# A change to a kernel

A Trainium2 kernel in Tile for eight cores. Each change is traced through the code before it is run; then its result is given, and at the end why.

## The inputs

From the reference program:

~~~python
D_MODEL = 1024
BATCH = 1
SEQ = 512
DEPTH = 2
DEC_BATCH = 1
DEC_SEQ = 256
PAST_LEN = 128
N_META = 16
BLOCK = 128
WINDOW = 128
N_HEADS = 8
N_KV_HEADS = 2
GQA_GROUP = N_HEADS // N_KV_HEADS
HEAD_DIM = 64
Q_DIM = N_HEADS * HEAD_DIM
KV_DIM = N_KV_HEADS * HEAD_DIM
POOL_DIM = D_MODEL // 2
POOL_WINDOWS = (2, 4, 8, 16)
N_POOL_GROUPS = len(POOL_WINDOWS)
POOL_GROUP = POOL_DIM // N_POOL_GROUPS
IN_DIM = Q_DIM + 2 * KV_DIM + POOL_DIM
MIX_DIM = Q_DIM + POOL_DIM
N_FOURIER_GROUPS = 4
FOURIER_GROUP = D_MODEL // N_FOURIER_GROUPS
D_FF = 2816
N_EVEN = (DEPTH + 1) // 2
N_ODD = DEPTH // 2
EPS = 1e-6
NEG_INF = -1e30
kernel_name = "hybrid_bidir_swa_pool_fnet_encoder"
_drawn_inputs = setup_float32
def setup_float32(seed: int = 0) -> dict:
    key = jax.random.key(0)
    ks = jax.random.split(key, 20)
    f32 = jnp.float32
    def nrm(k, shape, scale):
        return jax.random.normal(k, shape, f32) * scale
    def gain(k, shape):
        return 1.0 + 0.02 * jax.random.normal(k, shape, f32)
    return {
        "x_prompt": nrm(ks[0], (BATCH, SEQ, D_MODEL), 1.0),
        "x_sample": nrm(ks[1], (DEC_BATCH, DEC_SEQ, D_MODEL), 1.0),
        "meta_tokens": nrm(ks[2], (N_META, D_MODEL), 1.0),
        "norm_ffn1": gain(ks[3], (DEPTH, D_MODEL)),
        "ffn1_w_gate": nrm(ks[4], (DEPTH, D_MODEL, D_FF), D_MODEL ** -0.5),
        "ffn1_w_up": nrm(ks[5], (DEPTH, D_MODEL, D_FF), D_MODEL ** -0.5),
        "ffn1_w_down": nrm(ks[6], (DEPTH, D_FF, D_MODEL), D_FF ** -0.5),
        "norm_mix": gain(ks[7], (DEPTH, D_MODEL)),
        "w_in_ap": nrm(ks[8], (N_EVEN, D_MODEL, IN_DIM), D_MODEL ** -0.5),
        "attn_sink": nrm(ks[9], (N_EVEN, N_HEADS), 0.5),
        "pool_w": nrm(ks[10], (N_EVEN, N_POOL_GROUPS, POOL_GROUP, POOL_GROUP), POOL_GROUP ** -0.5),
        "pool_scale": gain(ks[11], (N_EVEN, POOL_DIM)),
        "w_out_ap": nrm(ks[12], (N_EVEN, MIX_DIM, D_MODEL), MIX_DIM ** -0.5),
        "w_out_fourier": nrm(ks[13], (N_ODD, D_MODEL, D_MODEL), D_MODEL ** -0.5),
        "norm_ffn2": gain(ks[14], (DEPTH, D_MODEL)),
        "ffn2_w_gate": nrm(ks[15], (DEPTH, D_MODEL, D_FF), D_MODEL ** -0.5),
        "ffn2_w_up": nrm(ks[16], (DEPTH, D_MODEL, D_FF), D_MODEL ** -0.5),
        "ffn2_w_down": nrm(ks[17], (DEPTH, D_FF, D_MODEL), D_FF ** -0.5),
        "norm_final": gain(ks[18], (D_MODEL,)),
    }
def setup_float32(seed=0):
    import zlib
    import numpy as np
    out = dict(_drawn_inputs(seed))
    spreads = {}
    factors = {'norm_ffn1': 5.222,
     'norm_mix': 3.657,
     'attn_sink': 60.352,
     'pool_scale': 5.024,
     'norm_ffn2': 6.078,
     'norm_final': 8.391}
    for name, (base, spread) in spreads.items():
        noise = np.random.default_rng([zlib.crc32(name.encode()), seed]).standard_normal(out[name].shape)
        drawn = base * np.exp(spread * noise) if base else spread * noise
        out[name] = __import__('jax').numpy.asarray(drawn.astype(out[name].dtype))
    for name, factor in factors.items():
        out[name] = (out[name] * factor).astype(out[name].dtype)
    return out
def setup_inputs():
    return {k: jnp.asarray(v).astype(jnp.bfloat16) for k, v in setup_float32(0).items()}
~~~

## The kernel

This version passes the check below.

~~~python
import math
import ml_dtypes
import numpy as np
import concourse.bass as bass
import concourse.tile as tile
from concourse import mybir
BF = mybir.dt.bfloat16
F32 = mybir.dt.float32
I32 = mybir.dt.int32
AF = mybir.ActivationFunctionType
ALU = mybir.AluOpType
ALL = ("core_a", "core_b", "hbm")
GROUPS = [list(range(8))]
EPS = 1e-6
D = 1024
FF = 352
MT = [(0, 128), (128, 128), (256, 96)]
CH = [
    dict(name="P1", seq=0, pos=0, T=256, tiles=[(0, 128), (128, 128)]),
    dict(name="P2", seq=0, pos=256, T=272, tiles=[(0, 128), (128, 128), (256, 16)]),
    dict(name="S", seq=1, pos=0, T=272, tiles=[(0, 128), (128, 128), (256, 16)]),
]
SEQS = [528, 272]
SEQ_TILES = [[(128 * i, min(128, L - 128 * i)) for i in range((L + 127) // 128)] for L in SEQS]
def input_shard_spec():
    return {
        "ffn1_w_gate": (None, None, ALL),
        "ffn1_w_up": (None, None, ALL),
        "ffn1_w_down": (None, ALL, None),
        "ffn2_w_gate": (None, None, ALL),
        "ffn2_w_up": (None, None, ALL),
        "ffn2_w_down": (None, ALL, None),
        "norm_mix": (None, ALL),
        "norm_ffn2": (None, ALL),
        "norm_final": (ALL,),
        "attn_sink": (None, ALL),
        "pool_w": (None, ("core_a", "core_b"), "hbm", None),
        "pool_scale": (None, ("core_a", "core_b")),
        "w_out_fourier": (None, None, ALL),
    }
def _bf(a):
    return np.ascontiguousarray(np.asarray(a, dtype=np.float64).astype(np.float32).astype(ml_dtypes.bfloat16))
def _dft(n, rows, cols, scale, fn):
    k = (np.outer(rows, cols) % n).astype(np.float64)
    return fn(2 * np.pi * k / n) * scale
def _consts():
    c = {}
    c["ident"] = _bf(np.eye(128))
    p = np.arange(128)[:, None]
    col = np.arange(384)[None, :]
    dist = np.abs(p + 128 - col)
    c["ndist"] = _bf(np.where(dist <= 128, -dist.astype(np.float64), -1e36))
    c["slopes"] = np.ascontiguousarray(np.tile((2.0 ** -(np.arange(8) + 1.0))[:, None, None], (1, 128, 1)).astype(np.float32))
    fr = np.arange(256)
    cf = _dft(256, fr, fr, 1.0 / 16.0, np.cos).reshape(2, 128, 256)
    sf = _dft(256, fr, fr, 1.0 / 16.0, np.sin).reshape(2, 128, 256)
    c["dftf"] = _bf(np.stack([cf, sf]).transpose(2, 0, 1, 3))
    for s, L in enumerate(SEQS):
        nt = len(SEQ_TILES[s])
        t = np.zeros((128, nt, 2, L))
        for i, (o, n) in enumerate(SEQ_TILES[s]):
            t[:n, i, 0] = _dft(L, np.arange(o, o + n), np.arange(L), L ** -0.5, np.cos)
            t[:n, i, 1] = -_dft(L, np.arange(o, o + n), np.arange(L), L ** -0.5, np.sin)
        c["dftl%d" % s] = _bf(t)
    nt = sum(len(x) for x in SEQ_TILES)
    pb = np.zeros((8, 128, nt, 144))
    for r in range(8):
        w = (2, 4, 8, 16)[r // 2]
        j = 0
        for s, L in enumerate(SEQS):
            B = np.zeros((L, L))
            for t in range(L):
                lo, hi = max(t - w // 2, 0), min(t + w - w // 2, L)
                B[lo:hi, t] = 1.0 / (hi - lo)
                B[t, t] -= 1.0
            for o, n in SEQ_TILES[s]:
                for q in range(144):
                    t = o - 8 + q
                    if 0 <= t < L:
                        pb[r, :n, j, q] = B[o : o + n, t]
                j += 1
    c["poolb"] = _bf(pb)
    return c
def kernel(tc, ins, outs):
    nc = tc.nc
    cst = {k: nc.inline_tensor(v, name="kc_" + k) for k, v in _consts().items()}
    pools = []
    def pool(name, bufs, psum=False):
        cm = tc.psum_pool(name=name, bufs=bufs) if psum else tc.sbuf_pool(name=name, bufs=bufs)
        pools.append(cm)
        return cm.__enter__()
    P = pool("persist", 1)
    X = pool("xload", 3)
    W = pool("work", 3)
    W2 = pool("work2", 2)
    PG = pool("pg", 2, True)
    PD = pool("pd", 3, True)
    PM = pool("pm", 1, True)
    def dma(out, in_, eng=None):
        return (eng or nc.sync).dma_start(out=out, in_=in_)
    def load(name, shape, dt, src, eng=None, tag=None):
        t = P.tile(shape, dt, name=name, tag=tag, bufs=3) if tag else P.tile(shape, dt, name=name)
        dma(t[:], src, eng)
        return t
    def x_rows(ch, off, n):
        src = ins["x_prompt"] if ch["seq"] == 0 else ins["x_sample"]
        a = ch["pos"] + off
        parts = []
        if a < 16:
            parts.append((0, 16 - a, ins["meta_tokens"][a:16, :]))
            parts.append((16 - a, n - (16 - a), src[0, 0 : a + n - 16, :]))
        else:
            parts.append((0, n, src[0, a - 16 : a - 16 + n, :]))
        return parts
    xt = {}
    def load_x(ci):
        for ti, (o, n) in enumerate(CH[ci]["tiles"]):
            t = X.tile([128, D], BF, name="xt", tag="xt", bufs=5)
            for p0, pn, src in x_rows(CH[ci], o, n):
                dma(t[p0 : p0 + pn, :], src)
            xt[ci, ti] = t
    wg, wu, wd = {}, {}, {}
    def load_w(f, l, which):
        k = (f, l)
        if which == "g":
            wg[k] = load("wg%d%d" % k, [128, 8, FF], BF, ins["ffn%d_w_gate" % f][l].rearrange("(k p) f -> p k f", p=128), tag="wg")
        elif which == "u":
            wu[k] = load("wu%d%d" % k, [128, 8, FF], BF, ins["ffn%d_w_up" % f][l].rearrange("(k p) f -> p k f", p=128), tag="wu")
        else:
            t = P.tile([128, 3, D], BF, name="wd%d%d" % k, tag="wd", bufs=3)
            src = ins["ffn%d_w_down" % f][l]
            dma(t[:, 0:2, :], src[0:256, :].rearrange("(k p) f -> p k f", p=128))
            dma(t[0:96, 2, :], src[256:352, :])
            wd[k] = t
    ident = P.tile([128, 128], BF, name="ident")
    grow = P.tile([16, 128], BF, name="grow")
    gcol = P.tile([128, 16], F32, name="gcol")
    grow1 = P.tile([1, 128], BF, name="grow1")
    gcol1 = P.tile([128, 1], F32, name="gcol1")
    G_MIX, G_F2, G_FIN, G_PS = [8, 9], [10, 11], 12, 13
    load_x(0)
    dma(ident[:], cst["ident"][:, :])
    nc.gpsimd.memset(grow[:], 0.0)
    nc.gpsimd.dma_start(out=grow[0:8, :], in_=ins["norm_ffn1"][0].rearrange("(k p) -> k p", p=128))
    nc.gpsimd.dma_start(out=grow[8:10, :], in_=ins["norm_mix"][:, :])
    nc.gpsimd.dma_start(out=grow[10:12, :], in_=ins["norm_ffn2"][:, :])
    nc.gpsimd.dma_start(out=grow[12:13, :], in_=ins["norm_final"][:].rearrange("(o p) -> o p", o=1))
    nc.gpsimd.dma_start(out=grow[13:14, :], in_=ins["pool_scale"][:, :])
    load_w(1, 0, "g")
    load_w(1, 0, "u")
    load_w(1, 0, "d")
    load_x(1)
    load_x(2)
    pid_s = nc.sync.partition_id()
    pid_p = nc.tensor.partition_id()
    ones = P.tile([128, 1], BF, name="ones")
    nc.vector.memset(ones[:], 1.0)
    ones8 = P.tile([8, 1], BF, name="ones8")
    nc.vector.memset(ones8[:], 1.0 / D)
    hb = [P.tile([128, 8, c["T"]], BF, name="hb" + c["name"]) for c in CH]
    own = [P.tile([128, c["T"]], BF, name="own" + c["name"]) for c in CH]
    row = [P.tile([1, c["T"]], BF, name="row" + c["name"]) for c in CH]
    rows = [P.tile([8, c["T"]], BF, name="rows" + c["name"]) for c in CH]
    send = [P.tile([128, 8, c["T"]], BF, name="send" + c["name"]) for c in CH]
    recv = [P.tile([128, 8, c["T"]], BF, name="recv" + c["name"]) for c in CH]
    h = [P.tile([128, c["T"]], F32, name="h" + c["name"]) for c in CH]
    rbc = [None] * 3
    rtok = [None] * 3
    def newton(v, out, n, tag):
        sh = W2.tile([128, n], I32, name="nsh", tag="nsh" + tag)
        nc.vector.tensor_single_scalar(sh[:], v[:].bitcast(I32), 1, op=ALU.logical_shift_right)
        y = W2.tile([128, n], F32, name="ny", tag="ny" + tag)
        nc.vector.tensor_scalar(y[:].bitcast(I32), sh[:], -1.0, float(0x5F3759DF), op0=ALU.mult, op1=ALU.add)
        for it in range(2):
            a = W2.tile([128, n], F32, name="na", tag="na" + tag)
            nc.vector.tensor_tensor(a[:], y[:], y[:], op=ALU.mult)
            b = W2.tile([128, n], F32, name="nb", tag="nb" + tag)
            nc.vector.scalar_tensor_tensor(b[:], in0=a[:], scalar=-0.5, in1=v[:], op0=ALU.mult, op1=ALU.mult)
            if it == 1:
                y2 = out
            else:
                y2 = W2.tile([128, n], F32, name="ny2", tag="ny2" + tag)
            nc.vector.scalar_tensor_tensor(y2[:], in0=b[:], scalar=1.5, in1=y[:], op0=ALU.add, op1=ALU.mult)
            y = y2
        return out
    def prep_gains():
        ps = PM.tile([128, 16], BF, name="psg0", tag="pm")
        nc.tensor.transpose(ps[:], grow[:], ident[:16, :16])
        nc.vector.tensor_copy(gcol[:], ps[:])
    def pro_stats(ci):
        ch = CH[ci]
        nt = len(ch["tiles"])
        v = W.tile([128, 3], F32, name="v", tag="v")
        nc.vector.memset(v[:], 1.0)
        ss = W.tile([128, 3], F32, name="ss0", tag="ss0")
        for ti, (o, n) in enumerate(ch["tiles"]):
            x = xt[ci, ti]
            junk = W2.tile([128, D], BF, name="junk", tag="junk")
            if ci == 0 and ti == 1:
                nc.vector.tensor_tensor_reduce(junk[:n, :], x[:n, :], x[:n, :], 1.0, 0.0, ALU.mult, ALU.add, ss[:n, ti : ti + 1])
            else:
                nc.scalar.activation(junk[:n, :], x[:n, :], AF.Square, accum_out=ss[:n, ti : ti + 1])
        full = sum(1 for _, n in ch["tiles"] if n == 128)
        nc.vector.tensor_scalar(v[:, :full], ss[:, :full], 1.0 / D, EPS, op0=ALU.mult, op1=ALU.add)
        if full < nt:
            n = ch["tiles"][-1][1]
            nc.vector.tensor_scalar(v[:n, full:nt], ss[:n, full:nt], 1.0 / D, EPS, op0=ALU.mult, op1=ALU.add)
        finish_stats(ci, v)
    def pro_transpose(ci):
        ch = CH[ci]
        for ti, (o, n) in enumerate(ch["tiles"]):
            x = xt[ci, ti]
            ps = PD.tile([128, 8, 128], BF, name="pst", tag="pd")
            for k in range(8):
                nc.tensor.transpose(ps[:, k, :n], x[:n, 128 * k : 128 * k + 128], ident[:n, :n])
            ka = 5
            nc.vector.tensor_tensor(hb[ci][:, 0:ka, o : o + n], ps[:, 0:ka, :n], gcol[:, 0:ka].unsqueeze(2).broadcast_to([128, ka, n]), op=ALU.mult)
            for k in range(ka, 8):
                nc.scalar.activation(hb[ci][:, k, o : o + n], ps[:, k, :n], AF.Copy, scale=gcol[:, k : k + 1])
    def pro_resid(ci):
        ch = CH[ci]
        ps2 = PM.tile([128, 512], BF, name="pst2", tag="pm")
        for ti, (o, n) in enumerate(ch["tiles"]):
            nc.tensor.transpose(ps2[:, o : o + n], xt[ci, ti][:n, bass.ds(pid_p * 128, 128)], ident[:n, :n])
        nc.scalar.copy(h[ci][:], ps2[:, : ch["T"]])
    def exchange_rs(ci):
        with tc.collective(replica_groups=GROUPS, shared_outs=[recv[ci][:]], sems=1, stream="c%d" % ci) as cc:
            inc = cc.remote_dma_broadcast_einops(recv[ci][:], send[ci][:], remote_sem=cc.sems[0], rearrange="R p S f -> S p R f")
            cc.wait_inc(cc.sems[0], inc, acquire=[recv[ci][:]])
    def exchange_ag(ci):
        with tc.collective(replica_groups=GROUPS, shared_outs=[hb[ci][:], rows[ci][:]], sems=2, stream="c%d" % ci) as cc:
            inc = cc.remote_dma_broadcast_einops(hb[ci][:], own[ci][:], remote_sem=cc.sems[0], repeat="R p f -> S p R f")
            inc2 = cc.remote_dma_broadcast_einops(rows[ci][:], row[ci][:], remote_sem=cc.sems[1], repeat="R p f -> S (R p) f")
            cc.wait_inc(cc.sems[0], inc, acquire=[hb[ci][:]])
            cc.wait_inc(cc.sems[1], inc2, acquire=[rows[ci][:]])
    def publish1(ci, gain):
        T = CH[ci]["T"]
        sq = W.tile([128, 272], BF, name="sq", tag="sq")
        nc.scalar.activation(sq[:, :T], h[ci][:], AF.Square)
        nc.vector.tensor_scalar(own[ci][:], h[ci][:], gain, None, op0=ALU.mult)
        return sq
    def publish2(ci, sq):
        T = CH[ci]["T"]
        ps = PM.tile([1, 512], F32, name="pss", tag="pm")
        nc.tensor.matmul(ps[:, :T], ones[:], sq[:, :T], start=True, stop=True)
        nc.scalar.copy(row[ci][:], ps[:, :T])
        exchange_ag(ci)
    def finish_stats(ci, v):
        r = W.tile([128, 3], F32, name="rt", tag="rt%d" % ci, bufs=2)
        newton(v, r, 3, "n")
        rh = W.tile([128, 3], BF, name="rh", tag="rh%d" % ci, bufs=2)
        nc.vector.tensor_copy(rh[:], r[:])
        rl = W.tile([128, 3], BF, name="rl", tag="rl%d" % ci, bufs=2)
        nc.vector.tensor_tensor(rl[:], r[:], rh[:], op=ALU.subtract)
        rtok[ci] = (r, rh, rl)
    def norm_stats(ci):
        ch = CH[ci]
        nt = len(ch["tiles"])
        v = W.tile([128, 3], F32, name="v", tag="v")
        nc.vector.memset(v[:], 1.0)
        ps = PM.tile([128, 4], F32, name="psr", tag="pm")
        for i, (o, n) in enumerate(ch["tiles"]):
            nc.tensor.matmul(ps[:n, i : i + 1], rows[ci][:, o : o + n], ones8[:], start=True, stop=True)
        full = sum(1 for _, n in ch["tiles"] if n == 128)
        nc.vector.tensor_scalar(v[:, :full], ps[:, :full], EPS, None, op0=ALU.add)
        if full < nt:
            n = ch["tiles"][-1][1]
            nc.vector.tensor_scalar(v[:n, full:nt], ps[:n, full:nt], EPS, None, op0=ALU.add)
        finish_stats(ci, v)
    def norm_bc(ci):
        ch = CH[ci]
        _, rh, rl = rtok[ci]
        pb = PM.tile([128, 512], F32, name="prb", tag="pm")
        for i, (o, n) in enumerate(ch["tiles"]):
            for j, t in enumerate((rh, rl)):
                nc.tensor.matmul(pb[:, o : o + n], t[:n, i : i + 1].broadcast_to([n, 128]), ident[:n, :n], start=j == 0, stop=j == 1)
        b = W.tile([128, 272], F32, name="rb", tag="rb%d" % ci, bufs=1)
        nc.scalar.copy(b[:, : ch["T"]], pb[:, : ch["T"]])
        rbc[ci] = b
    def ffn(ci, f, l, first=False, hooks={}):
        T = CH[ci]["T"]
        key = (f, l)
        act = W2.tile([128, 3, 272], BF, name="act", tag="act")
        pgs, pus = {}, {}
        def hook(n):
            for fn in hooks.get(n, ()):
                fn()
        def gate(mi):
            m0, mn = MT[mi]
            pgs[mi] = pg = PG.tile([128, 512], F32, name="psg", tag="g")
            for k in range(8):
                nc.tensor.matmul(pg[:mn, :T], wg[key][:, k, m0 : m0 + mn], hb[ci][:, k, :], start=k == 0, stop=k == 7)
        def up(mi):
            m0, mn = MT[mi]
            pus[mi] = pu = PG.tile([128, 512], F32, name="psu", tag="u")
            for k in range(8):
                nc.tensor.matmul(pu[:mn, :T], wu[key][:, k, m0 : m0 + mn], hb[ci][:, k, :], start=k == 0, stop=k == 7)
        def elem(mi):
            m0, mn = MT[mi]
            s = W.tile([128, 272], F32, name="sg", tag="sg")
            t = W.tile([128, 272], F32, name="tg", tag="tg")
            nc.vector.tensor_tensor(t[:mn, :T], pgs[mi][:mn, :T], rbc[ci][:mn, :T], op=ALU.mult)
            nc.scalar.activation(s[:mn, :T], t[:mn, :T], AF.Silu)
            nc.vector.tensor_tensor(act[:mn, mi, :T], pus[mi][:mn, :T], s[:mn, :T], op=ALU.mult)
        gate(0)
        if first:
            gate(1)
            norm_bc(ci)
            up(0)
            elem(0)
        else:
            norm_stats(ci)
            up(0)
            gate(1)
            norm_bc(ci)
            elem(0)
        hook("m0")
        up(1)
        elem(1)
        hook("m1")
        gate(2)
        up(2)
        elem(2)
        hook("m2")
        for m in range(8):
            pd = PD.tile([128, 512], F32, name="psd", tag="pd")
            for ki, (k0, kn) in enumerate(MT):
                nc.tensor.matmul(pd[:, :T], wd[key][:kn, ki, 128 * m : 128 * m + 128], act[:kn, ki, :T], start=ki == 0, stop=ki == 2)
            if m in (4, 6, 7):
                nc.vector.tensor_copy(send[ci][:, m, :], pd[:, :T])
            else:
                nc.scalar.copy(send[ci][:, m, :], pd[:, :T])
            hook("d%d" % m)
        exchange_rs(ci)
        hook("end")
    def reduce_add(ci, kind):
        T = CH[ci]["T"]
        a = W2.tile([128, 4, 272], BF, name="ra", tag="ra", bufs=1)
        nc.vector.tensor_tensor(a[:, :, :T], recv[ci][:, 0:4, :], recv[ci][:, 4:8, :], op=ALU.add)
        b = W2.tile([128, 2, 272], F32, name="rb2", tag="rb2", bufs=1)
        nc.vector.tensor_tensor(b[:, :, :T], a[:, 0:2, :T], a[:, 2:4, :T], op=ALU.add)
        c = W2.tile([128, 272], F32, name="rc", tag="rc", bufs=1)
        nc.vector.tensor_tensor(c[:, :T], b[:, 0, :T], b[:, 1, :T], op=ALU.add)
        if kind == "ffn":
            d = W2.tile([128, 272], F32, name="rd", tag="rd", bufs=1)
            nc.vector.scalar_tensor_tensor(d[:, :T], in0=c[:, :T], scalar=0.5, in1=rbc[ci][:, :T], op0=ALU.mult, op1=ALU.mult)
            nc.vector.tensor_tensor(h[ci][:], h[ci][:], d[:, :T], op=ALU.add)
        else:
            nc.vector.tensor_tensor(h[ci][:], h[ci][:], c[:, :T], op=ALU.add)
    w_in = P.tile([128, 8, 256], BF, name="w_in")
    w_loc = P.tile([128, D], BF, name="w_loc")
    w_pg = P.tile([128, D], BF, name="w_pg")
    wpl = P.tile([64, 128], BF, name="wpl")
    negd = P.tile([128, 384], BF, name="negd")
    bias = P.tile([128, 384], F32, name="abias")
    slp1 = P.tile([128, 1], F32, name="slp1")
    sinkb = P.tile([128, 1], BF, name="sinkb")
    sink = P.tile([128, 1], F32, name="sink")
    poolb = P.tile([128, 8, 144], BF, name="poolb")
    sbufs = [P.tile([128, 385], F32, name="s_%d" % i) for i in range(3)]
    def load_mixer():
        wi = ins["w_in_ap"][0]
        offs = [pid_s * 64, (pid_s // 4) * 64 + 512, (pid_s // 4) * 64 + 640, pid_s * 64 + 768]
        for q in range(4):
            dma(w_in[:, :, 64 * q : 64 * q + 64], wi[:, bass.ds(offs[q], 64)].rearrange("(k p) f -> p k f", p=128))
        wo = ins["w_out_ap"][0]
        dma(w_loc[0:64, :], wo[bass.ds(pid_s * 64, 64), :])
        dma(w_pg[:], wo[bass.ds((pid_s // 2) * 128 + 512, 128), :])
        dma(wpl[:], ins["pool_w"][0, 0])
        dma(negd[:], cst["ndist"][:, :])
        dma(slp1[:], cst["slopes"][bass.ds(pid_s, 1), :, :].rearrange("o p q -> (o p) q"))
        dma(grow1[:], ins["norm_ffn1"][1:2, bass.ds(pid_s * 128, 128)])
        dma(sinkb[:], ins["attn_sink"][0:1, 0:1].broadcast_to([128, 1]))
        dma(poolb[:], cst["poolb"][bass.ds(pid_s, 1), :, :, :].rearrange("o p t q -> (o p) t q"))
    def prep_mixer():
        pg1 = PM.tile([128, 2], BF, name="pg1", tag="pm")
        nc.tensor.transpose(pg1[:, 0:1], grow1[:], ident[:1, :1])
        nc.vector.tensor_copy(gcol1[:], pg1[:, 0:1])
        nc.vector.tensor_scalar(bias[:], negd[:], slp1[:], None, op0=ALU.mult)
        nc.vector.tensor_copy(sink[:], sinkb[:])
        for s in sbufs:
            nc.vector.tensor_copy(s[:, 384:385], sinkb[:])
        pt = PM.tile([128, 128], BF, name="wplT", tag="pm")
        nc.tensor.transpose(pt[:, :64], wpl[:], ident[:64, :64])
        wplT = P.tile([128, 64], BF, name="wplT")
        nc.scalar.activation(wplT[:], pt[:, :64], AF.Copy, scale=gcol[:, G_PS : G_PS + 1])
        for hf in range(2):
            pw = PD.tile([128, 512], F32, name="pwc", tag="pd")
            nc.tensor.matmul(pw[64:128, :], wplT[:], w_pg[:, 512 * hf : 512 * hf + 512], start=True, stop=True)
            nc.scalar.copy(w_loc[64:128, 512 * hf : 512 * hf + 512], pw[64:128, :])
    qT = [P.tile([64, L], BF, name="qT%d" % s) for s, L in enumerate(SEQS)]
    kT = [P.tile([64, L], BF, name="kT%d" % s) for s, L in enumerate(SEQS)]
    vu = [[P.tile([128, 128], BF, name="vu%d_%d" % (s, i)) for i in range(len(SEQ_TILES[s]))] for s in range(2)]
    mixT = [P.tile([128, L], BF, name="mixT%d" % s) for s, L in enumerate(SEQS)]
    def in_proj(ci, hooks={}):
        ch = CH[ci]
        T, s, pos = ch["T"], ch["seq"], ch["pos"]
        def vproj(i):
            o, n = ch["tiles"][i]
            pv = PG.tile([128, 512], F32, name="pvu", tag="u")
            for k in range(8):
                nc.tensor.matmul(pv[:n, :128], hb[ci][:, k, o : o + n], w_in[:, k, 128:256], start=k == 0, stop=k == 7)
            nc.scalar.activation(vu[s][(pos + o) // 128][:n, :], pv[:n, :128], AF.Copy, scale=rtok[ci][0][:n, i : i + 1])
        pq = PG.tile([128, 512], F32, name="pqk", tag="g")
        for k in range(8):
            nc.tensor.matmul(pq[:, :T], w_in[:, k, 0:128], hb[ci][:, k, :], start=k == 0, stop=k == 7)
        norm_stats(ci)
        vproj(0)
        vproj(1)
        norm_bc(ci)
        nc.vector.scalar_tensor_tensor(qT[s][:, pos : pos + T], in0=pq[0:64, :T], scalar=0.125, in1=rbc[ci][0:64, :T], op0=ALU.mult, op1=ALU.mult)
        nc.vector.tensor_tensor(kT[s][:, pos : pos + T], pq[64:128, :T], rbc[ci][64:128, :T], op=ALU.mult)
        if len(ch["tiles"]) > 2:
            vproj(2)
    class Attn:
        def __init__(self, s, i):
            self.s, self.i = s, i
            L = SEQS[s]
            self.q0, self.qn = SEQ_TILES[s][i]
            self.k0, self.k1 = max(0, self.q0 - 128), min(L, self.q0 + 256)
            self.kn = self.k1 - self.k0
            self.lo = 384 - self.kn
            self.kts = [j for j in range(len(SEQ_TILES[s])) if self.k0 <= SEQ_TILES[s][j][0] < self.k1]
        def score(self, sb):
            s, qn, lo = self.s, self.qn, self.lo
            c0 = self.k0 - (self.q0 - 128)
            ps = PG.tile([128, 512], F32, name="pqk2", tag="g")
            nc.tensor.matmul(ps[:qn, : self.kn], qT[s][:, self.q0 : self.q0 + qn], kT[s][:, self.k0 : self.k1], start=True, stop=True)
            m = W.tile([128, 1], F32, name="am", tag="am")
            nc.vector.tensor_tensor_reduce(sb[:qn, lo:384], ps[:qn, : self.kn], bias[:qn, c0 : c0 + self.kn], 1.0, sink[:qn, :], ALU.add, ALU.max, m[:qn, :])
            nm = W.tile([128, 1], F32, name="anm", tag="anm")
            nc.vector.tensor_scalar(nm[:qn, :], m[:qn, :], -1.0, None, op0=ALU.mult)
            self.pe = W.tile([128, 385], BF, name="ape", tag="ape")
            self.den = W.tile([128, 1], F32, name="aden", tag="aden")
            nc.scalar.activation(self.pe[:qn, lo:385], sb[:qn, lo:385], AF.Exp, bias=nm[:qn, :], accum_out=self.den[:qn, :])
        def normalize(self):
            qn, lo = self.qn, self.lo
            rec = W.tile([128, 1], F32, name="arec", tag="arec")
            nc.vector.reciprocal(rec[:qn, :], self.den[:qn, :])
            self.pn = W.tile([128, 384], BF, name="apn", tag="apn")
            nc.vector.tensor_scalar(self.pn[:qn, lo:384], self.pe[:qn, lo:384], rec[:qn, :], None, op0=ALU.mult)
        def flip(self):
            s, qn = self.s, self.qn
            pt = PD.tile([128, 3, 128], BF, name="apt", tag="pd")
            self.pT = W.tile([128, 3, 128], BF, name="apT", tag="apT")
            for a, j in enumerate(self.kts):
                ko, kk = SEQ_TILES[s][j]
                c = self.lo + ko - self.k0
                nc.tensor.transpose(pt[:kk, a, :qn], self.pn[:qn, c : c + kk], ident[:qn, :qn])
            nf = sum(1 for j in self.kts if SEQ_TILES[s][j][1] == 128)
            if nf:
                nc.scalar.copy(self.pT[:, :nf, :qn], pt[:, :nf, :qn])
            if nf < len(self.kts):
                kk = SEQ_TILES[s][self.kts[-1]][1]
                nc.vector.tensor_copy(self.pT[:kk, nf, :qn], pt[:kk, nf, :qn])
        def mix(self):
            s, i, qn, q0 = self.s, self.i, self.qn, self.q0
            po = PG.tile([128, 512], F32, name="apo", tag="u")
            base = 0 if s == 0 else len(SEQ_TILES[0])
            srcs = [(i, 8, 0, qn)]
            if i > 0:
                srcs.append((i - 1, 136, 0, min(8, qn)))
            if i + 1 < len(SEQ_TILES[s]):
                srcs.append((i + 1, 0, qn - 8, 8))
            for a, (j, b0, o0, w) in enumerate(srcs):
                kk = SEQ_TILES[s][j][1]
                nc.tensor.matmul(po[64:128, o0 : o0 + w], vu[s][j][:kk, 64:128], poolb[:kk, base + j, b0 : b0 + w], start=a == 0, stop=a == len(srcs) - 1)
            for a, j in enumerate(self.kts):
                kk = SEQ_TILES[s][j][1]
                nc.tensor.matmul(po[0:64, :qn], vu[s][j][:kk, 0:64], self.pT[:kk, a, :qn], start=a == 0, stop=a == len(self.kts) - 1)
            nc.vector.tensor_copy(mixT[s][:, q0 : q0 + qn], po[:, :qn])
    cnt = [0]
    def attention(jobs, after={}):
        ts = [Attn(s, i) for s, i in jobs]
        n = len(ts)
        for t in range(n + 2):
            if t < n:
                ts[t].score(sbufs[cnt[0] % 3])
                cnt[0] += 1
            if 0 <= t - 1 < n:
                ts[t - 1].normalize()
            if 0 <= t - 2 < n:
                ts[t - 2].mix()
                for fn in after.get(t - 2, ()):
                    fn()
            if 0 <= t - 1 < n:
                ts[t - 1].flip()
    def out_proj(ci):
        ch = CH[ci]
        T, s, pos = ch["T"], ch["seq"], ch["pos"]
        for m in range(8):
            pd = PD.tile([128, 512], F32, name="pso", tag="pd")
            nc.tensor.matmul(pd[:, :T], w_loc[:, 128 * m : 128 * m + 128], mixT[s][:, pos : pos + T], start=True, stop=True)
            if m % 2:
                nc.vector.tensor_copy(send[ci][:, m, :], pd[:, :T])
            else:
                nc.scalar.copy(send[ci][:, m, :], pd[:, :T])
        exchange_rs(ci)
    wf = P.tile([128, 8, 128], BF, name="wf")
    dftf = P.tile([128, 2, 2, 256], BF, name="dftf")
    dftl = [P.tile([128, len(SEQ_TILES[s]), 2, L], BF, name="dftl%d" % s) for s, L in enumerate(SEQS)]
    wcs = P.tile([128, 8, 256], BF, name="wcs")
    ftok = [[P.tile([128, 256], BF, name="ft%d_%d" % (s, i)) for i in range(len(SEQ_TILES[s]))] for s in range(2)]
    def load_fourier():
        dma(wf[:], ins["w_out_fourier"][0].rearrange("(k p) f -> p k f", p=128))
        dma(dftf[:], cst["dftf"][:, :, :, :])
        for s in range(2):
            dma(dftl[s][:], cst["dftl%d" % s][:, :, :, :])
    def prep_fourier():
        wv = wf[:].rearrange("p (g k) f -> p g k f", k=2)
        ov = wcs[:].rearrange("p (g m) f -> p g m f", m=2)
        for cs in range(2):
            for m in range(2):
                pw = PD.tile([128, 4, 128], F32, name="pwf", tag="pd")
                for k in range(2):
                    nc.tensor.matmul(pw[:], dftf[:, cs, k, 128 * m : 128 * m + 128], wv[:, :, k, :], start=k == 0, stop=k == 1)
                nc.scalar.copy(ov[:, :, m, 128 * cs : 128 * cs + 128], pw[:])
    def fourier1(ci):
        ch = CH[ci]
        s, pos = ch["seq"], ch["pos"]
        norm_stats(ci)
        for i, (o, n) in enumerate(ch["tiles"]):
            pf = PG.tile([128, 512], F32, name="pf1", tag="g" if i % 2 else "u")
            for k in range(8):
                nc.tensor.matmul(pf[:n, :256], hb[ci][:, k, o : o + n], wcs[:, k, :], start=k == 0, stop=k == 7)
            nc.scalar.activation(ftok[s][(pos + o) // 128][:n, :], pf[:n, :256], AF.Copy, scale=rtok[ci][0][:n, i : i + 1])
    def fourier2(ci):
        ch = CH[ci]
        T, s, pos = ch["T"], ch["seq"], ch["pos"]
        pf = PD.tile([128, 512], F32, name="pf2", tag="pd")
        nt = len(SEQ_TILES[s])
        for i, (o, n) in enumerate(SEQ_TILES[s]):
            for cs in range(2):
                nc.tensor.matmul(pf[:, :T], ftok[s][i][:n, 128 * cs : 128 * cs + 128], dftl[s][:n, i, cs, pos : pos + T], start=i == 0 and cs == 0, stop=i == nt - 1 and cs == 1)
        nc.vector.tensor_tensor(h[ci][:], h[ci][:], pf[:, :T], op=ALU.add)
    def final(ci):
        ch = CH[ci]
        norm_stats(ci)
        for i, (o, n) in enumerate(ch["tiles"]):
            ps = PD.tile([128, 8, 128], BF, name="psf", tag="pd")
            for k in range(8):
                nc.tensor.transpose(ps[:n, k, :], hb[ci][:, k, o : o + n], ident[:])
            ot = W2.tile([128, 8, 128], BF, name="ot", tag="ot")
            nc.vector.tensor_scalar(ot[:n, 0:4], ps[:n, 0:4], rtok[ci][0][:n, i : i + 1], None, op0=ALU.mult)
            nc.scalar.activation(ot[:n, 4:8], ps[:n, 4:8], AF.Copy, scale=rtok[ci][0][:n, i : i + 1])
            a = ch["pos"] + o
            skip = max(0, 16 - a)
            a0 = a + skip - 16
            dst = outs[ch["seq"]][0, a0 : a0 + n - skip, :]
            dma(dst, ot[skip:n].rearrange("p k f -> p (k f)"))
    def pub_hooks(ci, kind, gain):
        st = {}
        def a():
            reduce_add(ci, kind)
            st["sq"] = publish1(ci, gain)
        def b():
            publish2(ci, st["sq"])
        return a, b
    def col(i):
        return gcol[:, i : i + 1]
    def run():
        prep_gains()
        pro_stats(0)
        pro_transpose(0)
        ffn(0, 1, 0, first=True, hooks={"m0": [lambda: pro_resid(0)], "m1": [lambda: pro_stats(1), lambda: pro_transpose(1)], "d7": [lambda: pro_resid(1)]})
        load_mixer()
        for q in "gud":
            load_w(2, 0, q)
        a, b = pub_hooks(0, "ffn", col(G_MIX[0]))
        ffn(1, 1, 0, first=True, hooks={"m1": [lambda: pro_stats(2), lambda: pro_transpose(2)], "m2": [a], "d5": [b], "d7": [lambda: pro_resid(2)]})
        for q in "gud":
            load_w(1, 1, q)
        load_fourier()
        for q in "gud":
            load_w(2, 1, q)
        a, b = pub_hooks(1, "ffn", col(G_MIX[0]))
        ffn(2, 1, 0, first=True, hooks={"m0": [prep_mixer], "m2": [a], "d5": [b]})
        in_proj(0)
        in_proj(1)
        a, b = pub_hooks(2, "ffn", col(G_MIX[0]))
        attention([(0, 0), (0, 1), (0, 2), (0, 3), (0, 4)], {1: [lambda: out_proj(0), a, b], 4: [lambda: out_proj(1)]})
        prep_fourier()
        in_proj(2)
        a, b = pub_hooks(0, "mix", col(G_F2[0]))
        attention([(1, 0), (1, 1), (1, 2)], {0: [a, b], 2: [lambda: out_proj(2)]})
        a, b = pub_hooks(1, "mix", col(G_F2[0]))
        a()
        b()
        a, b = pub_hooks(2, "mix", col(G_F2[0]))
        ffn(0, 2, 0, hooks={"m2": [a], "d5": [b]})
        a, b = pub_hooks(0, "ffn", gcol1[:])
        ffn(1, 2, 0, hooks={"m2": [a], "d5": [b]})
        a, b = pub_hooks(1, "ffn", gcol1[:])
        ffn(2, 2, 0, hooks={"m2": [a], "d5": [b]})
        a, b = pub_hooks(2, "ffn", gcol1[:])
        ffn(0, 1, 1, hooks={"m2": [a], "d5": [b]})
        a, b = pub_hooks(0, "ffn", col(G_MIX[1]))
        ffn(1, 1, 1, hooks={"m2": [a], "d5": [b]})
        a, b = pub_hooks(1, "ffn", col(G_MIX[1]))
        ffn(2, 1, 1, hooks={"m2": [a], "d5": [b]})
        fourier1(0)
        fourier1(1)
        sq = []
        for c in range(2):
            fourier2(c)
            sq.append(publish1(c, col(G_F2[1])))
        for c in range(2):
            publish2(c, sq[c])
        a, b = pub_hooks(2, "ffn", col(G_MIX[1]))
        a()
        b()
        fourier1(2)
        fourier2(2)
        s2 = publish1(2, col(G_F2[1]))
        publish2(2, s2)
        ffn(0, 2, 1)
        a, b = pub_hooks(0, "ffn", col(G_FIN))
        ffn(1, 2, 1, hooks={"m2": [a], "d5": [b]})
        a, b = pub_hooks(1, "ffn", col(G_FIN))
        ffn(2, 2, 1, hooks={"m1": [lambda: final(0)], "m2": [a], "d5": [b]})
        a, b = pub_hooks(2, "ffn", col(G_FIN))
        final(1)
        a()
        b()
        final(2)
    ET = mybir.EngineType
    with tc.manual_schedule(engines={ET.PE, ET.Activation, ET.DVE}):
        run()
    for cm in reversed(pools):
        cm.__exit__(None, None, None)
~~~

## The check

Each version is built for the chip and then run in the instruction-level simulator with its race detector on. The run must end, and the outputs must be finite and agree with the reference within bounds. A version can fail by a data race, a semaphore race, a deadlock, NaN or inf, wrong values, a read of memory that it has not written, or a refusal by the build. The simulator fills memory that was never written with NaN and refuses most reads of bytes that still belong to an earlier tile. Tile gives a tile its slot at its first write; tiles of one tag take their slots in the order in which the code first writes them, while other ready work may be reordered; a deadlock over slots is found when the kernel is built.

## Change 1, to the kernel above

~~~diff
--- before.py
+++ after.py
@@ -133,23 +133,22 @@
             dma(t[0:96, 2, :], src[256:352, :])
             wd[k] = t
     ident = P.tile([128, 128], BF, name="ident")
-    grow = P.tile([16, 128], BF, name="grow")
+    grow = P.tile([14, 128], BF, name="grow")
     gcol = P.tile([128, 16], F32, name="gcol")
     grow1 = P.tile([1, 128], BF, name="grow1")
     gcol1 = P.tile([128, 1], F32, name="gcol1")
     G_MIX, G_F2, G_FIN, G_PS = [8, 9], [10, 11], 12, 13
     load_x(0)
     dma(ident[:], cst["ident"][:, :])
-    nc.gpsimd.memset(grow[:], 0.0)
-    nc.gpsimd.dma_start(out=grow[0:8, :], in_=ins["norm_ffn1"][0].rearrange("(k p) -> k p", p=128))
-    nc.gpsimd.dma_start(out=grow[8:10, :], in_=ins["norm_mix"][:, :])
-    nc.gpsimd.dma_start(out=grow[10:12, :], in_=ins["norm_ffn2"][:, :])
-    nc.gpsimd.dma_start(out=grow[12:13, :], in_=ins["norm_final"][:].rearrange("(o p) -> o p", o=1))
-    nc.gpsimd.dma_start(out=grow[13:14, :], in_=ins["pool_scale"][:, :])
+    dma(grow[0:8, :], ins["norm_ffn1"][0].rearrange("(k p) -> k p", p=128))
+    dma(grow[8:10, :], ins["norm_mix"][:, :])
+    dma(grow[10:12, :], ins["norm_ffn2"][:, :])
+    dma(grow[12:13, :], ins["norm_final"][:].rearrange("(o p) -> o p", o=1))
+    dma(grow[13:14, :], ins["pool_scale"][:, :])
     load_w(1, 0, "g")
     load_w(1, 0, "u")
+    load_x(1)
     load_w(1, 0, "d")
-    load_x(1)
     load_x(2)
     pid_s = nc.sync.partition_id()
     pid_p = nc.tensor.partition_id()
@@ -185,8 +184,8 @@
         return out
     def prep_gains():
         ps = PM.tile([128, 16], BF, name="psg0", tag="pm")
-        nc.tensor.transpose(ps[:], grow[:], ident[:16, :16])
-        nc.vector.tensor_copy(gcol[:], ps[:])
+        nc.tensor.transpose(ps[:, :14], grow[:], ident[:14, :14])
+        nc.vector.tensor_copy(gcol[:, :14], ps[:, :14])
     def pro_stats(ci):
         ch = CH[ci]
         nt = len(ch["tiles"])
@@ -277,11 +276,11 @@
         b = W.tile([128, 272], F32, name="rb", tag="rb%d" % ci, bufs=1)
         nc.scalar.copy(b[:, : ch["T"]], pb[:, : ch["T"]])
         rbc[ci] = b
-    def ffn(ci, f, l, first=False, hooks={}):
+    def ffn(ci, f, l, stats=False, hooks={}):
         T = CH[ci]["T"]
         key = (f, l)
         act = W2.tile([128, 3, 272], BF, name="act", tag="act")
-        pgs, pus = {}, {}
+        pgs, pus, pds = {}, {}, {}
         def hook(n):
             for fn in hooks.get(n, ()):
                 fn()
@@ -302,43 +301,63 @@
             nc.vector.tensor_tensor(t[:mn, :T], pgs[mi][:mn, :T], rbc[ci][:mn, :T], op=ALU.mult)
             nc.scalar.activation(s[:mn, :T], t[:mn, :T], AF.Silu)
             nc.vector.tensor_tensor(act[:mn, mi, :T], pus[mi][:mn, :T], s[:mn, :T], op=ALU.mult)
+        def down(m, k0, k1):
+            if k0 == 0:
+                pds[m] = PD.tile([128, 512], F32, name="psd", tag="pd")
+            for ki in range(k0, k1):
+                kn = MT[ki][1]
+                nc.tensor.matmul(pds[m][:, :T], wd[key][:kn, ki, 128 * m : 128 * m + 128], act[:kn, ki, :T], start=ki == 0, stop=ki == 2)
+        def evac(m):
+            if m in (2, 5):
+                nc.vector.tensor_copy(send[ci][:, m, :], pds[m][:, :T])
+            else:
+                nc.scalar.copy(send[ci][:, m, :], pds[m][:, :T])
         gate(0)
-        if first:
-            gate(1)
-            norm_bc(ci)
-            up(0)
-            elem(0)
-        else:
+        if stats:
             norm_stats(ci)
-            up(0)
+        hook("g0")
+        up(0)
+        if stats:
             gate(1)
             norm_bc(ci)
             elem(0)
+        else:
+            elem(0)
+            hook("u0")
+            gate(1)
         hook("m0")
         up(1)
+        hook("u1")
         elem(1)
         hook("m1")
         gate(2)
+        hook("g2")
         up(2)
         elem(2)
         hook("m2")
-        for m in range(8):
-            pd = PD.tile([128, 512], F32, name="psd", tag="pd")
-            for ki, (k0, kn) in enumerate(MT):
-                nc.tensor.matmul(pd[:, :T], wd[key][:kn, ki, 128 * m : 128 * m + 128], act[:kn, ki, :T], start=ki == 0, stop=ki == 2)
-            if m in (4, 6, 7):
-                nc.vector.tensor_copy(send[ci][:, m, :], pd[:, :T])
-            else:
-                nc.scalar.copy(send[ci][:, m, :], pd[:, :T])
+        for m in range(3):
+            down(m, 0, 2)
+        for m in range(3):
+            down(m, 2, 3)
+            evac(m)
+            hook("d%d" % m)
+        for m in range(3, 8):
+            down(m, 0, 3)
+            evac(m)
             hook("d%d" % m)
         exchange_rs(ci)
         hook("end")
-    def reduce_add(ci, kind):
+    half = {}
+    def reduce_a(ci):
         T = CH[ci]["T"]
         a = W2.tile([128, 4, 272], BF, name="ra", tag="ra", bufs=1)
         nc.vector.tensor_tensor(a[:, :, :T], recv[ci][:, 0:4, :], recv[ci][:, 4:8, :], op=ALU.add)
-        b = W2.tile([128, 2, 272], F32, name="rb2", tag="rb2", bufs=1)
+        b = W2.tile([128, 2, 272], BF, name="rb2", tag="rb2", bufs=1)
         nc.vector.tensor_tensor(b[:, :, :T], a[:, 0:2, :T], a[:, 2:4, :T], op=ALU.add)
+        half[ci] = b
+    def reduce_b(ci, kind):
+        T = CH[ci]["T"]
+        b = half[ci]
         c = W2.tile([128, 272], F32, name="rc", tag="rc", bufs=1)
         nc.vector.tensor_tensor(c[:, :T], b[:, 0, :T], b[:, 1, :T], op=ALU.add)
         if kind == "ffn":
@@ -392,7 +411,7 @@
     kT = [P.tile([64, L], BF, name="kT%d" % s) for s, L in enumerate(SEQS)]
     vu = [[P.tile([128, 128], BF, name="vu%d_%d" % (s, i)) for i in range(len(SEQ_TILES[s]))] for s in range(2)]
     mixT = [P.tile([128, L], BF, name="mixT%d" % s) for s, L in enumerate(SEQS)]
-    def in_proj(ci, hooks={}):
+    def in_proj(ci, stats=True):
         ch = CH[ci]
         T, s, pos = ch["T"], ch["seq"], ch["pos"]
         def vproj(i):
@@ -404,10 +423,12 @@
         pq = PG.tile([128, 512], F32, name="pqk", tag="g")
         for k in range(8):
             nc.tensor.matmul(pq[:, :T], w_in[:, k, 0:128], hb[ci][:, k, :], start=k == 0, stop=k == 7)
-        norm_stats(ci)
+        if stats:
+            norm_stats(ci)
         vproj(0)
         vproj(1)
-        norm_bc(ci)
+        if stats:
+            norm_bc(ci)
         nc.vector.scalar_tensor_tensor(qT[s][:, pos : pos + T], in0=pq[0:64, :T], scalar=0.125, in1=rbc[ci][0:64, :T], op0=ALU.mult, op1=ALU.mult)
         nc.vector.tensor_tensor(kT[s][:, pos : pos + T], pq[64:128, :T], rbc[ci][64:128, :T], op=ALU.mult)
         if len(ch["tiles"]) > 2:
@@ -470,10 +491,10 @@
                 nc.tensor.matmul(po[0:64, :qn], vu[s][j][:kk, 0:64], self.pT[:kk, a, :qn], start=a == 0, stop=a == len(self.kts) - 1)
             nc.vector.tensor_copy(mixT[s][:, q0 : q0 + qn], po[:, :qn])
     cnt = [0]
-    def attention(jobs, after={}):
+    def attention(jobs):
         ts = [Attn(s, i) for s, i in jobs]
         n = len(ts)
-        for t in range(n + 2):
+        def step(t):
             if t < n:
                 ts[t].score(sbufs[cnt[0] % 3])
                 cnt[0] += 1
@@ -481,10 +502,9 @@
                 ts[t - 1].normalize()
             if 0 <= t - 2 < n:
                 ts[t - 2].mix()
-                for fn in after.get(t - 2, ()):
-                    fn()
             if 0 <= t - 1 < n:
                 ts[t - 1].flip()
+        return [lambda t=t: step(t) for t in range(n + 2)]
     def out_proj(ci):
         ch = CH[ci]
         T, s, pos = ch["T"], ch["seq"], ch["pos"]
@@ -506,19 +526,18 @@
         dma(dftf[:], cst["dftf"][:, :, :, :])
         for s in range(2):
             dma(dftl[s][:], cst["dftl%d" % s][:, :, :, :])
-    def prep_fourier():
+    def prep_fourier(cs, m):
         wv = wf[:].rearrange("p (g k) f -> p g k f", k=2)
         ov = wcs[:].rearrange("p (g m) f -> p g m f", m=2)
-        for cs in range(2):
-            for m in range(2):
-                pw = PD.tile([128, 4, 128], F32, name="pwf", tag="pd")
-                for k in range(2):
-                    nc.tensor.matmul(pw[:], dftf[:, cs, k, 128 * m : 128 * m + 128], wv[:, :, k, :], start=k == 0, stop=k == 1)
-                nc.scalar.copy(ov[:, :, m, 128 * cs : 128 * cs + 128], pw[:])
-    def fourier1(ci):
+        pw = PD.tile([128, 4, 128], F32, name="pwf", tag="pd")
+        for k in range(2):
+            nc.tensor.matmul(pw[:], dftf[:, cs, k, 128 * m : 128 * m + 128], wv[:, :, k, :], start=k == 0, stop=k == 1)
+        nc.scalar.copy(ov[:, :, m, 128 * cs : 128 * cs + 128], pw[:])
+    def fourier1(ci, stats=True):
         ch = CH[ci]
         s, pos = ch["seq"], ch["pos"]
-        norm_stats(ci)
+        if stats:
+            norm_stats(ci)
         for i, (o, n) in enumerate(ch["tiles"]):
             pf = PG.tile([128, 512], F32, name="pf1", tag="g" if i % 2 else "u")
             for k in range(8):
@@ -533,95 +552,136 @@
             for cs in range(2):
                 nc.tensor.matmul(pf[:, :T], ftok[s][i][:n, 128 * cs : 128 * cs + 128], dftl[s][:n, i, cs, pos : pos + T], start=i == 0 and cs == 0, stop=i == nt - 1 and cs == 1)
         nc.vector.tensor_tensor(h[ci][:], h[ci][:], pf[:, :T], op=ALU.add)
-    def final(ci):
-        ch = CH[ci]
-        norm_stats(ci)
+    def final(ci, split=4, stats=True):
+        ch = CH[ci]
+        if stats:
+            norm_stats(ci)
         for i, (o, n) in enumerate(ch["tiles"]):
             ps = PD.tile([128, 8, 128], BF, name="psf", tag="pd")
             for k in range(8):
                 nc.tensor.transpose(ps[:n, k, :], hb[ci][:, k, o : o + n], ident[:])
             ot = W2.tile([128, 8, 128], BF, name="ot", tag="ot")
-            nc.vector.tensor_scalar(ot[:n, 0:4], ps[:n, 0:4], rtok[ci][0][:n, i : i + 1], None, op0=ALU.mult)
-            nc.scalar.activation(ot[:n, 4:8], ps[:n, 4:8], AF.Copy, scale=rtok[ci][0][:n, i : i + 1])
+            if split:
+                nc.vector.tensor_scalar(ot[:n, 0:split], ps[:n, 0:split], rtok[ci][0][:n, i : i + 1], None, op0=ALU.mult)
+            nc.scalar.activation(ot[:n, split:8], ps[:n, split:8], AF.Copy, scale=rtok[ci][0][:n, i : i + 1])
             a = ch["pos"] + o
             skip = max(0, 16 - a)
             a0 = a + skip - 16
             dst = outs[ch["seq"]][0, a0 : a0 + n - skip, :]
             dma(dst, ot[skip:n].rearrange("p k f -> p (k f)"))
-    def pub_hooks(ci, kind, gain):
+    def pub(ci, kind, gain):
         st = {}
-        def a():
-            reduce_add(ci, kind)
+        def b():
+            reduce_b(ci, kind)
+        def c():
             st["sq"] = publish1(ci, gain)
-        def b():
+        def d():
             publish2(ci, st["sq"])
-        return a, b
+        return (lambda: reduce_a(ci)), b, c, d
     def col(i):
         return gcol[:, i : i + 1]
+    def later(f, l, q):
+        def go():
+            k = (f, l)
+            d, t = {"g": (wg, "wg"), "u": (wu, "wu"), "d": (wd, "wd")}[q]
+            w = 3 if q == "d" else 8
+            tile_ = P.tile([128, w, D if q == "d" else FF], BF, name="%s%d%d" % (t, f, l), tag=t, bufs=3)
+            nc.vector.memset(tile_[0:1, 0, 0:1], 0.0)
+            if q == "d":
+                nc.vector.memset(tile_[0:1, 2, 0:1], 0.0)
+                src = ins["ffn%d_w_down" % f][l]
+                dma(tile_[:, 0:2, :], src[0:256, :].rearrange("(k p) f -> p k f", p=128))
+                dma(tile_[0:96, 2, :], src[256:352, :])
+            else:
+                src = ins["ffn%d_w_%s" % (f, "gate" if q == "g" else "up")][l]
+                dma(tile_[:], src.rearrange("(k p) f -> p k f", p=128))
+            d[k] = tile_
+        return go
+    def steady(prev, kind, gain, nxt, bc=True, load=(), extra={}):
+        hk = {}
+        if prev is not None:
+            a, b, c, d = pub(prev, kind, gain)
+            hk = {"u1": [a], "m1": [b], "m2": [c], "d1": [d]}
+        if nxt is not None:
+            hk["d4"] = [lambda: norm_stats(nxt)]
+            if bc:
+                hk["d7"] = [lambda: norm_bc(nxt)]
+        hk["m1"] = hk.get("m1", []) + list(load)
+        for k, v in extra.items():
+            hk[k] = hk.get(k, []) + v
+        return hk
     def run():
         prep_gains()
         pro_stats(0)
         pro_transpose(0)
-        ffn(0, 1, 0, first=True, hooks={"m0": [lambda: pro_resid(0)], "m1": [lambda: pro_stats(1), lambda: pro_transpose(1)], "d7": [lambda: pro_resid(1)]})
-        load_mixer()
-        for q in "gud":
-            load_w(2, 0, q)
-        a, b = pub_hooks(0, "ffn", col(G_MIX[0]))
-        ffn(1, 1, 0, first=True, hooks={"m1": [lambda: pro_stats(2), lambda: pro_transpose(2)], "m2": [a], "d5": [b], "d7": [lambda: pro_resid(2)]})
-        for q in "gud":
-            load_w(1, 1, q)
+        norm_bc(0)
+        ffn(0, 1, 0, hooks={"u0": [lambda: pro_resid(0)], "m1": [lambda: pro_stats(1), lambda: pro_transpose(1)], "m2": [lambda: pro_resid(1)], "d7": [lambda: norm_bc(1)]})
+        ffn(1, 1, 0, hooks=steady(0, "ffn", col(G_MIX[0]), None, load=[load_mixer], extra={"m0": [lambda: pro_stats(2)], "g2": [lambda: pro_transpose(2)], "d7": [lambda: norm_bc(2)]}))
+        ffn(2, 1, 0, hooks=steady(1, "ffn", col(G_MIX[0]), 0, load=[later(2, 0, "g"), later(2, 0, "u"), later(2, 0, "d")], extra={"m0": [prep_mixer], "d3": [lambda: pro_resid(2)]}))
+        in_proj(0, stats=False)
+        in_proj(1)
+        a, b, c, d = pub(2, "ffn", col(G_MIX[0]))
+        a0, b0, c0, d0 = pub(0, "mix", col(G_F2[0]))
+        st = attention([(0, i) for i in range(5)])
+        st[0]()
+        a()
+        st[1]()
+        b()
+        c()
+        st[2]()
+        d()
         load_fourier()
-        for q in "gud":
-            load_w(2, 1, q)
-        a, b = pub_hooks(1, "ffn", col(G_MIX[0]))
-        ffn(2, 1, 0, first=True, hooks={"m0": [prep_mixer], "m2": [a], "d5": [b]})
-        in_proj(0)
-        in_proj(1)
-        a, b = pub_hooks(2, "ffn", col(G_MIX[0]))
-        attention([(0, 0), (0, 1), (0, 2), (0, 3), (0, 4)], {1: [lambda: out_proj(0), a, b], 4: [lambda: out_proj(1)]})
-        prep_fourier()
+        st[3]()
+        out_proj(0)
+        st[4]()
+        st[5]()
+        a0()
+        b0()
+        c0()
+        st[6]()
+        d0()
+        out_proj(1)
         in_proj(2)
-        a, b = pub_hooks(0, "mix", col(G_F2[0]))
-        attention([(1, 0), (1, 1), (1, 2)], {0: [a, b], 2: [lambda: out_proj(2)]})
-        a, b = pub_hooks(1, "mix", col(G_F2[0]))
+        for cs in range(2):
+            for m in range(2):
+                prep_fourier(cs, m)
+        st = attention([(1, i) for i in range(3)])
+        a, b, c, d = pub(1, "mix", col(G_F2[0]))
+        st[0]()
+        ffn(0, 2, 0, stats=True, hooks={
+            "g0": [st[1]], "m0": [st[2]], "u1": [a], "m1": [b, c, st[3]], "g2": [d, st[4]],
+            "m2": [lambda: out_proj(2)], "d7": [lambda: norm_stats(1), lambda: norm_bc(1)]})
+        a, b, c, d = pub(2, "mix", col(G_F2[0]))
+        ffn(1, 2, 0, hooks=steady(0, "ffn", gcol1[:], 2, load=[later(1, 1, "g"), later(1, 1, "u")], extra={"g0": [a, b, c], "u0": [d]}))
+        ffn(2, 2, 0, hooks=steady(1, "ffn", gcol1[:], 0, load=[later(1, 1, "d")]))
+        ffn(0, 1, 1, hooks=steady(2, "ffn", gcol1[:], 1, load=[later(2, 1, "g")]))
+        ffn(1, 1, 1, hooks=steady(0, "ffn", col(G_MIX[1]), 2, load=[later(2, 1, "u")]))
+        ffn(2, 1, 1, hooks=steady(1, "ffn", col(G_MIX[1]), 0, bc=False, load=[later(2, 1, "d")]))
+        fourier1(0, stats=False)
+        fourier1(1)
+        a, b, c, d = pub(2, "ffn", col(G_MIX[1]))
         a()
         b()
-        a, b = pub_hooks(2, "mix", col(G_F2[0]))
-        ffn(0, 2, 0, hooks={"m2": [a], "d5": [b]})
-        a, b = pub_hooks(0, "ffn", gcol1[:])
-        ffn(1, 2, 0, hooks={"m2": [a], "d5": [b]})
-        a, b = pub_hooks(1, "ffn", gcol1[:])
-        ffn(2, 2, 0, hooks={"m2": [a], "d5": [b]})
-        a, b = pub_hooks(2, "ffn", gcol1[:])
-        ffn(0, 1, 1, hooks={"m2": [a], "d5": [b]})
-        a, b = pub_hooks(0, "ffn", col(G_MIX[1]))
-        ffn(1, 1, 1, hooks={"m2": [a], "d5": [b]})
-        a, b = pub_hooks(1, "ffn", col(G_MIX[1]))
-        ffn(2, 1, 1, hooks={"m2": [a], "d5": [b]})
-        fourier1(0)
-        fourier1(1)
-        sq = []
-        for c in range(2):
-            fourier2(c)
-            sq.append(publish1(c, col(G_F2[1])))
-        for c in range(2):
-            publish2(c, sq[c])
-        a, b = pub_hooks(2, "ffn", col(G_MIX[1]))
-        a()
-        b()
+        c()
+        fourier2(0)
+        s0 = publish1(0, col(G_F2[1]))
+        d()
+        fourier2(1)
+        s1 = publish1(1, col(G_F2[1]))
+        publish2(0, s0)
+        publish2(1, s1)
         fourier1(2)
         fourier2(2)
         s2 = publish1(2, col(G_F2[1]))
-        publish2(2, s2)
-        ffn(0, 2, 1)
-        a, b = pub_hooks(0, "ffn", col(G_FIN))
-        ffn(1, 2, 1, hooks={"m2": [a], "d5": [b]})
-        a, b = pub_hooks(1, "ffn", col(G_FIN))
-        ffn(2, 2, 1, hooks={"m1": [lambda: final(0)], "m2": [a], "d5": [b]})
-        a, b = pub_hooks(2, "ffn", col(G_FIN))
-        final(1)
+        ffn(0, 2, 1, stats=True, hooks={"g0": [lambda: publish2(2, s2)], "d4": [lambda: norm_stats(1)], "d7": [lambda: norm_bc(1)]})
+        ffn(1, 2, 1, hooks=steady(0, "ffn", col(G_FIN), 2))
+        ffn(2, 2, 1, hooks=steady(1, "ffn", col(G_FIN), None, extra={"m0": [lambda: final(0)]}))
+        a, b, c, d = pub(2, "ffn", col(G_FIN))
+        final(1, split=0)
         a()
         b()
+        c()
+        d()
         final(2)
     ET = mybir.EngineType
     with tc.manual_schedule(engines={ET.PE, ET.Activation, ET.DVE}):
~~~

### Trace

1. The diff, hunk by hunk.
 - Prologue: `grow` goes from 16 to 14 partitions, its memset goes, its five loads move from the GpSimd queue to `nc.sync`, and `load_x(1)` moves ahead of `load_w(1, 0, "d")`.
 - `prep_gains`: the transpose and copy cover 14 columns.
 - `ffn`: `first` becomes `stats`. New hooks g0, u0, u1 and g2. The down projection opens three `pd` groups before closing them. `evac` moves m = 2, 5 to DVE.
 - `reduce_add` splits into `reduce_a` and `reduce_b`. `rb2` becomes BF and is kept in `half`.
 - `in_proj`, `fourier1` and `final` get `stats`, and `final` gets `split`.
 - `attention` returns a list of steps. `prep_fourier` takes one (cs, m).
 - `later` allocates weight tiles with a DVE memset as first write. `steady` builds the hook tables.
 - `run` is reordered.

2. Is every byte of `grow` and `gcol` written before it is read? The loads write rows 0:8, 8:10, 10:12, 12:13 and 13:14, all 14. The transpose reads `grow[:]` with `ident[:14, :14]`. `gcol[:, :14]` is written, and the highest column read is `G_PS` = 13, so columns 14 and 15 stay unread. The loads do not cast, so the sync queue may carry them. The output is 14 bf16 columns, an even run starting at column 0; the Trainium skill's PSUM page says a 2-byte transpose writes in pairs, and 14 makes whole pairs.

3. Can the five `xt` slots stall? Eight tiles are written: 2 + 3 + 3. `load_x(0)` and `load_x(1)` fill all five. The first two tiles of S need `pro_resid(0)`, hook u0 of the first `ffn`. The third needs an x1 tile, free after `pro_resid(1)` at m2 of that `ffn`. Everything that `ffn` reads is loaded ahead of `load_x(2)`, so the wait ends.

4. Is `rbc[ci]` set before each `ffn` with stats=False?
 - ffn(0,1,0): `norm_bc(0)` just before, from `pro_stats(0)`.
 - ffn(1,1,0): d7 of the previous one, with `pro_stats(1)` at m1.
 - ffn(2,1,0): `pro_stats(2)` at m0 and `norm_bc(2)` at d7 of ffn(1,1,0); `pro_transpose(2)` at g2 fills `hb[2]`.
 - ffn(1,2,0): d7 of ffn(0,2,0). `rows[1]` was published at g2.
 - ffn(2,2,0), ffn(0,1,1), ffn(1,1,1), ffn(2,1,1): d4/d7 of the predecessor, with nxt = 2, 0, 1, 2.
 - ffn(1,2,1) from ffn(0,2,1), and ffn(2,2,1) from ffn(1,2,1).
 `in_proj(0, stats=False)` follows ffn(2,1,0) with nxt=0. `fourier1(0, stats=False)` needs only `rtok[0]`, set with bc=False. All are set.

5. Does a new `norm_bc(ci)` overwrite the single `rb%d` slot before `reduce_b` reads the old factor? Chunk 0: `norm_bc(0)` at d7 of ffn(2,1,0) follows `reduce_b(0)` at m1 of ffn(1,1,0). A middle case: ffn(0,1,1) d7 calls `norm_bc(1)`; the reader is `reduce_b(1)` at m1 of ffn(2,2,0), earlier. Last: `norm_bc(2)` at d7 of ffn(1,2,1); the reader `b()` after `fourier1(1)` is earlier. `in_proj(2)` recomputes factor 2 after `b()` in the attention block. No inversion.

6. Can `rb2`, one slot, be held twice? Pairs: u1 to m1 in every steady `ffn` and in ffn(0,2,0); `a(); st[1](); b()`; `a0(); b0()`; `a(); b()` after `fourier1(1)` and after `final(1, split=0)`; g0 `[a, b, c]` in ffn(1,2,0), finished before u1 there. No second `reduce_a` falls between. The BF output adds one rounding to a chain whose `ra` was already BF; it is an elementwise `tensor_tensor`, and the final add writes F32.

7. The down projection: `down(0..2, 0, 2)` opens three tiles of `pd`, bufs=3, with ki = 0, 1, then ki = 2 closes each. Does one group's start clear another's bits? By the skill's PSUM page the zero region is one 2 KiB bank, and each tile is padded to its own bank. Does a hook take `pd` while three are open? d0 is empty, d1 is `publish2` (tag `pm`), and m = 3 opens its tile after `evac(0)`. m2 hooks (`out_proj(2)`, `pro_resid(1)`) finish first. No fourth slot is wanted.

8. PSUM tag `g`, bufs=2, in ffn(0,2,0) with stats=True. Order of first writes: score(0), gate(0), score(1) at g0, gate(1), and only then `norm_bc` and `elem(0)`. `elem(0)`, the reader of gate(0), needs `norm_bc`, whose PE matmuls come after gate(1). If gate(1) had to take gate(0)'s slot, PE would wait on itself. Slots come from a pool of free ones: gate(0) holds one, score(1) takes the other after score(0)'s `tensor_tensor_reduce`, and frees it at its own `tensor_tensor_reduce`, whose inputs come from `qT`, `kT`, `bias` and `sink`. Gate(1) then gets score(1)'s slot. A strict rotation would deadlock here; allocation from the free slots does not.

9. The rest of that `ffn`: st[2] at m0 has score(2) on `g`, with only gate(1) live, and mix(0) on `u` after `elem(0)`. st[3] at m1 and st[4] at g2 use `u` when no up tile is live. `out_proj(2)` at m2 follows mix(2) in st[4]. The pool terms read `vu[1]`, all written by `in_proj(2)`. st[1] on DVE comes before `norm_bc` but waits on nothing after it.

10. Sequence 0: `out_proj(0)` reads columns 0:256, tiles 0 and 1; st[3] ran mix(1). `out_proj(1)` reads 256:528, and st[6] ran mix(4). The `ffn` residual add for chunk 0 precedes `b0`, and `a0` follows `out_proj(0)`'s exchange.

11. `later`: does the memset wait on a live slot? `wg` order is (1,0), (2,0), (1,1), (2,1) on three slots. Only (2,1) at m1 of ffn(0,1,1) needs reuse, of (1,0), last read in ffn(2,1,0). `wu` and `wd` reuse later still. The DMA overwrites the memset bytes with a tracked WAW. `wd` index 2 rows 96:128 stay unwritten, and `kn` = 96 never reads them. (1,1) "d" arrives in ffn(2,2,0), before ffn(0,1,1).

12. Mixer and Fourier data: `load_mixer` is traced at m1 of ffn(1,1,0) and `prep_mixer` reads at m0 of ffn(2,1,0). `load_fourier` precedes the four `prep_fourier` calls, which cover all of `wcs`. `fourier2(0)` and `fourier2(1)` follow `fourier1(0)` and `fourier1(1)`. `sq`, bufs=3: at most two live (`c()` and s0, then s0 and s1).

13. Exchanges: `hb[ci]` readers end before each new gather, for example `publish2(2, s2)` at g0 after `fourier1(2)`, and `d` for chunk 1 at g2 after `in_proj(1)`. `recv[0]` is read by `a0` before ffn(0,2,0) sends again. Every exchange is traced after its producers and depends on no later one.

14. `final(0)` at m0 of ffn(2,2,1): `rows[0]` was published at d1 of ffn(1,2,1). `split=0` gives ACT all eight blocks, so `ot` is fully written.

15. Weighing: no buffer is read unwritten, no factor is replaced early, and growth is nil. The riskiest new access is gate(1) in ffn(0,2,0) after score(1), closed by score(1)'s `tensor_tensor_reduce` freeing the second slot. The added BF rounding is the minor remaining risk. The forecast is a pass.

Verdict before the run: it passes the check (chance of passing: 82 in 100).

### Result

The version passed the check.

## Why change 1 passed

A near version deadlocked:

~~~text
concourse.bass_interp.DeadlockException: Deadlock detected!
Tile xt_149 (needed by I-150, InstDMACopy from kernel.py::100) is waiting for a slot of tag 'xt' (without tag= or offset=, a tile's tag is its name) of pool 'xload' (bufs=5); all of that tag's slots are held by xt_135, xt_137, xt_139, xt_144, xt_147.
If the tiles on a line above must be live at the same time, raise bufs= for their tag or give some of them another tag.
Core 0, ins I-525, InstActivation from kernel.py::201 deadlocked waiting for instruction I-150, InstDMACopy from kernel.py::100 to complete in instruction I-525
[cut]
~~~

From that version to this one:

~~~diff
--- before.py
+++ after.py
@@ -616,6 +616,6 @@
         pro_transpose(0)
         norm_bc(0)
-        ffn(0, 1, 0, hooks={"m1": [lambda: pro_stats(1), lambda: pro_transpose(1)], "d4": [lambda: pro_resid(0)], "d7": [lambda: norm_bc(1)]})
-        ffn(1, 1, 0, hooks=steady(0, "ffn", col(G_MIX[0]), None, load=[load_mixer], extra={"m0": [lambda: pro_stats(2)], "g2": [lambda: pro_transpose(2)], "d4": [lambda: pro_resid(1)], "d7": [lambda: norm_bc(2)]}))
+        ffn(0, 1, 0, hooks={"u0": [lambda: pro_resid(0)], "m1": [lambda: pro_stats(1), lambda: pro_transpose(1)], "m2": [lambda: pro_resid(1)], "d7": [lambda: norm_bc(1)]})
+        ffn(1, 1, 0, hooks=steady(0, "ffn", col(G_MIX[0]), None, load=[load_mixer], extra={"m0": [lambda: pro_stats(2)], "g2": [lambda: pro_transpose(2)], "d7": [lambda: norm_bc(2)]}))
         ffn(2, 1, 0, hooks=steady(1, "ffn", col(G_MIX[0]), 0, load=[later(2, 0, "g"), later(2, 0, "u"), later(2, 0, "d")], extra={"m0": [prep_mixer], "d3": [lambda: pro_resid(2)]}))
         in_proj(0, stats=False)
~~~

The break was nearest at the five `xt` slots. P1, P2 and S write 2 + 3 + 3 tiles; S's third tile gets a slot only when a P2 tile is released, and the last reader of each P2 tile is a transpose in `pro_resid(1)`. Here `"m2": [lambda: pro_resid(1)]` sits in `ffn(0, 1, 0)`, before `pro_stats(2)` at m0 of `ffn(1, 1, 0)`. `pro_resid(0)` at u0 frees P1's two slots for S's first two tiles.

In the near version `pro_resid(1)` stood at d4 of `ffn(1, 1, 0)`. The message does not name chunks, but the numbers fit the load order: the gap from xt_139 to xt_144 is the load into xt_139, the `wd` tile and its two loads, and the gap from xt_144 to xt_147 is the two loads into S's first tile. So xt_135, xt_137 and xt_139 are P2, xt_144 and xt_147 S's first two, xt_149 S's third. I-525 is the `AF.Square` in `pro_stats(2)`, waiting for I-150: no other activation in the code reads an `xt` tile. Under `manual_schedule` for PE, Activation and DVE the code's order holds. The Silus in `elem(1)` and `elem(2)` come after that Square, the down matmuls need `act`, and PE reaches the d4 transposes only after them, so the release waits on I-525.

The rule comes from the message and the code: a slot's last reader must not stand behind a wait for that slot's next tile. The original kernel kept it with `pro_resid(1)` at d7 of `ffn(0, ...)`.

On a chip. No chip run of this version is shown, and a pass in the simulator leaves that open.

The trace in hindsight. The forecast was right. Step 3 decided it: it counts eight tiles on five slots and names `pro_resid(0)` at u0 and `pro_resid(1)` at m2 as the releases; the near run shows that the second is needed. It left out that the reader to beat is `pro_stats(2)`, which comes after m2, at m0 of the next `ffn`.

Step 15 ranked gate(1) in `ffn(0, 2, 0)` as the riskiest access instead. Step 8 rests there on slots coming from a free pool, not a rotation, and the pass is consistent with that. The pass also settles step 15's doubt: the BF `rb2` stays within the bounds.

To carry over. When hooks that hold a tile's last read are moved in a manually ordered kernel, count the tag's live tiles and check that the read which frees a slot comes before the first instruction waiting on the tile that needs it.
